# A change to a kernel

A Trainium2 kernel in raw Bass. Each change is traced through the code before it is run; then its result is given, and at the end why.

## The inputs

From the reference program:

~~~python
D_MODEL = 1024
BATCH = 1
SEQ = 512
DEPTH = 1
D_MIX = D_MODEL
MLSTM_WIDTH = D_MIX // 2
N_MLSTM_HEADS = 4
HEAD_DIM = MLSTM_WIDTH // N_MLSTM_HEADS
POOL_WIDTH = D_MIX - MLSTM_WIDTH
POOL_WINDOWS = (2, 4, 8, 16)
N_POOL_GROUPS = len(POOL_WINDOWS)
POOL_GROUP_DIM = POOL_WIDTH // N_POOL_GROUPS
CONV_WIDTH = 4
CHUNK = 64
D_FF = 2816
EPS = 1e-6
OFF_QK = 0
OFF_V = 2 * MLSTM_WIDTH
OFF_O = 3 * MLSTM_WIDTH
OFF_G = 4 * MLSTM_WIDTH
OFF_P = OFF_G + 2 * N_MLSTM_HEADS
D_IN_PROJ = OFF_P + POOL_WIDTH
kernel_name = "hymba_mlstm_pool_macaron"
_drawn_inputs = setup_inputs
def setup_inputs(seed: int = 0) -> dict:
    key = jax.random.key(seed)
    ks = jax.random.split(key, 24)
    nrm = lambda k, shape, scale: jax.random.normal(k, shape, jnp.float32) * scale
    gain = lambda k, shape: 1.0 + 0.1 * jax.random.normal(k, shape, jnp.float32)
    col_scale = jnp.ones((D_IN_PROJ,), jnp.float32).at[OFF_G:OFF_P].set(0.1)
    w_in = nrm(ks[5], (DEPTH, D_MODEL, D_IN_PROJ), D_MODEL ** -0.5) * col_scale
    b_i = nrm(ks[6], (DEPTH, N_MLSTM_HEADS), 0.1)
    b_f = jnp.linspace(3.0, 6.0, N_MLSTM_HEADS, dtype=jnp.float32)[None, :] + nrm(ks[7], (DEPTH, N_MLSTM_HEADS), 0.1)
    return {
        "x": nrm(ks[0], (BATCH, SEQ, D_MODEL), 1.0),
        "ffn1_norm": gain(ks[1], (DEPTH, D_MODEL)),
        "ffn1_w_gate": nrm(ks[2], (DEPTH, D_MODEL, D_FF), D_MODEL ** -0.5),
        "ffn1_w_up": nrm(ks[3], (DEPTH, D_MODEL, D_FF), D_MODEL ** -0.5),
        "ffn1_w_down": nrm(ks[4], (DEPTH, D_FF, D_MODEL), D_FF ** -0.5),
        "mix_norm": gain(ks[8], (DEPTH, D_MODEL)),
        "w_in": w_in,
        "b_gates": jnp.concatenate([b_i, b_f], axis=-1),
        "conv_w": nrm(ks[9], (DEPTH, CONV_WIDTH, 2 * MLSTM_WIDTH), CONV_WIDTH ** -0.5),
        "conv_b": nrm(ks[10], (DEPTH, 2 * MLSTM_WIDTH), 0.01),
        "mh_norm": gain(ks[11], (DEPTH, MLSTM_WIDTH)),
        "pool_w": nrm(ks[12], (DEPTH, N_POOL_GROUPS, POOL_GROUP_DIM, POOL_GROUP_DIM), POOL_GROUP_DIM ** -0.5),
        "pool_scale": gain(ks[13], (DEPTH, POOL_WIDTH)),
        "w_out": nrm(ks[14], (DEPTH, D_MIX, D_MODEL), D_MIX ** -0.5),
        "ffn2_norm": gain(ks[15], (DEPTH, D_MODEL)),
        "ffn2_w_gate": nrm(ks[16], (DEPTH, D_MODEL, D_FF), D_MODEL ** -0.5),
        "ffn2_w_up": nrm(ks[17], (DEPTH, D_MODEL, D_FF), D_MODEL ** -0.5),
        "ffn2_w_down": nrm(ks[18], (DEPTH, D_FF, D_MODEL), D_FF ** -0.5),
        "final_norm": gain(ks[19], (D_MODEL,)),
    }
def setup_inputs(seed=0):
    import zlib
    import numpy as np
    out = dict(_drawn_inputs(seed))
    spreads = {}
    factors = {'conv_b': 24.57}
    for name, (base, spread) in spreads.items():
        noise = np.random.default_rng([zlib.crc32(name.encode()), seed]).standard_normal(out[name].shape)
        drawn = base * np.exp(spread * noise) if base else spread * noise
        out[name] = __import__('jax').numpy.asarray(drawn.astype(out[name].dtype))
    for name, factor in factors.items():
        out[name] = (out[name] * factor).astype(out[name].dtype)
    return out
~~~

## The kernel

This version passes the check below. Parts that the changes do not touch are left out, as marked.

~~~python
from contextlib import ExitStack
import numpy as np
import concourse.bass as bass
from concourse import mybir
F32 = mybir.dt.float32
F32R = mybir.dt.float32r
I32 = mybir.dt.int32
ALU = mybir.AluOpType
ACT = mybir.ActivationFunctionType
P = 128
T = 512
D = 1024
KD = D // P
FF = 2816
FB = FF // P
HEADS = 4
TB = T // P
EPS = 1e-6
ROOT_EPS = 1e-3
K_SCALE = float(P) ** -0.5
WINDOWS = (2, 4, 8, 16)
MAXWIN = 16
TINY = 1e-37
RSQRT_SEED = float(0x5F1FFFF9)
RSQRT_A, RSQRT_B = 0.703952253, 2.38924456
UNIT = 8 * P
SLOTS = 4
RAWS = 2
DN_UNITS = 3
PLAIN = (4, 2)
NSP = (FB - PLAIN[0], FB - PLAIN[1])
SB = (0, NSP[0])
UPP1 = 0
DN1 = UPP1 + 2 * PLAIN[0]
MIX = DN1 + DN_UNITS * KD
QK_UNIT = [MIX + i for i in (1, 2, 3, 4, 6, 7, 9, 10)]
V_UNIT = [MIX + i for i in (5, 8, 11, 12)]
O_UNIT = MIX + 13
PL_UNIT = O_UNIT + HEADS
WO_UNIT = PL_UNIT + HEADS
UPP2 = WO_UNIT + KD
DN2 = UPP2 + 2 * PLAIN[1]
N_UNITS = DN2 + DN_UNITS * KD
SUP = (N_UNITS, N_UNITS + 2 * NSP[0])
AFTER = (DN1, DN2)
N_ROWS = N_UNITS + 2 * (NSP[0] + NSP[1])
PLAIN_BANKS = ((0, 1), (2, 3), (4, 5), (6, 1))
HALF = T // 2
KH = KD // 2
# ... lines 50 to 56 stand in the diff
STEPS = 10
LAST_STEPS = 4
IDLE = 4
FIRST_DVE = 5
HSTEPS = STEPS + 1
MEAN_AT = (4, 5, 4, 4, 4)
V_GAIN = 0
V_CONVW = V_GAIN + 4 * KD
V_CONVB = V_CONVW + 4 * KD
V_MH = V_CONVB + KD
V_PSC = V_MH + HEADS
V_BG = V_PSC + HEADS
V_MEAN_D = V_BG + 1
V_MEAN_H = V_MEAN_D + 1
V_INV = V_MEAN_H + 1
V_EPS = V_INV + HEADS * MAXWIN
N_VEC = V_EPS + 1
S_OFF = {0: 0, 1: 512, 3: 896, 2: 1024}
S_COLS = 1280
def build_layer(nc, weights, pool_w, x_t, vecs, consts, neg_rows, root_rows, norm_rows, out):
    ctx = ExitStack()
    with ctx:
        def sb(name, shape, dt=F32):
            return ctx.enter_context(nc.sbuf_tensor(name, shape, dt))
        def sem(name):
            return ctx.enter_context(nc.semaphore(name))
        raw = sb("raw", [P, RAWS, UNIT])
        sums = sb("sums", [P, 4, T])
        w_hi = sb("w_hi", [P, SLOTS, UNIT], F32R)
        w_lo = sb("w_lo", [P, SLOTS, UNIT], F32R)
        x = sb("x", [P, KD, T])
        xg_hi = sb("xg_hi", [P, KD, T], F32R)
        xg_lo = sb("xg_lo", [P, KD, T], F32R)
        act_hi = sb("act_hi", [P, FB, T], F32R)
        act_lo = sb("act_lo", [P, FB, T], F32R)
        QK, VB, SC, PO, PW = 0, 8, 12, 15, 17
        work = sb("work", [P, 5, T])
        rinv = sb("rinv", [P, T])
        vec = sb("vec", [P, N_VEC])
        ident = sb("ident", [P, P])
        ones = sb("ones", [P, P])
        mask = sb("mask", [P, P])
        rcol = sb("rcol", [P, TB])
        ycol = sb("ycol", [P, TB])
        tcol = sb("tcol", [P, TB])
# ... lines 102 to 108 left out
        with ExitStack() as ffn_only:
            xe_hi = ffn_only.enter_context(nc.sbuf_tensor("xe_hi", [P, 3, KH, HALF], F32R))
            xe_lo = ffn_only.enter_context(nc.sbuf_tensor("xe_lo", [P, 3, KH, HALF], F32R))
# ... lines 112 to 118 left out
        ps = ctx.enter_context(nc.psum_tensor("ps", [P, 8, T], F32))
# ... lines 120 to 122 left out
        g_half = (work[:, 0, 0:HALF], work[:, 0, HALF:T])
        u_half = (work[:, 1, 0:HALF], work[:, 1, HALF:T])
        p1_sb = (work[:, 2, 0:HALF], work[:, 2, HALF:T])
        p5_sb = (work[:, 3, 0:HALF], work[:, 3, HALF:T])
        u2_sb = (work[:, 4, 0:HALF], work[:, 4, HALF:T])
        b1_sb = sums[:, 1]
        tt = sums[:, 2:4].rearrange("p a n -> p (a n)")
        ps_a = ps[:, 7, 0:HALF]
        ps_b = (ps[:, 4, 0:HALF], ps[:, 5, 0:HALF])
        ps_c = (ps[:, 6, 0:HALF], ps[:, 0, 0:HALF])
# ... lines 133 to 135 left out
        y_half = [t[:].rearrange("p k n -> p (k n)").rearrange("p (d n) -> p d n", n=HALF) for t in (sums, raw)]
# ... lines 137 to 149 left out
        v_bank = (0, 7, 5, 6)
        def proj_bank(i):
            return (1 + i) % 2
        raw_in = [sem(f"raw_in{i}") for i in range(RAWS)]
        x_in = [sem(f"x_in{i}") for i in range(KD)]
        first_in = [sem(f"first_in{i}") for i in range(KD)]
        vec_in, const_in, pw_in, stored = sem("vec_in"), sem("const_in"), sem("pw_in"), sem("stored")
        zero_hi, first_hi, first_lo = sem("zero_hi"), sem("first_hi"), sem("first_lo")
        early_hi, early_lo, half_used = sem("early_hi"), sem("early_lo"), sem("half_used")
        hi_made, lo_made, unit_used = sem("hi_made"), sem("lo_made"), sem("unit_used")
        x_new, xhi_made, xg_made = sem("x_new"), sem("xhi_made"), sem("xg_made")
        sq_made, ssq_made, ssq_zero = sem("sq_made"), sem("ssq_made"), sem("ssq_zero")
        ms_made, rep_made, rinv_made = sem("ms_made"), sem("rep_made"), sem("rinv_made")
        col_step = sem("col_step")
        gate_scaled, silu_made = sem("gate_scaled"), sem("silu_made")
        prod_made, act_hi_made, act_made = sem("prod_made"), sem("act_hi_made"), sem("act_made")
        b1_made, t_step, t_hi_made, te_made, b11_made = sem("b1_made"), sem("t_step"), sem("t_hi_made"), sem("te_made"), sem("b11_made")
        blk_in = [sem(f"blk_in{i}") for i in range(4)]
        s_made = {i: sem(f"s{i}_made") for i in (1, 2, 3, 4)}
        f_hi = {i: sem(f"f_hi{i}") for i in PLACE}
        f_lo = {i: sem(f"f_lo{i}") for i in PLACE}
        p_done = {i: sem(f"p_done{i}") for i in PLACE}
        p1_copied, p5_copied, u2_copied = sem("p1_copied"), sem("p5_copied"), sem("u2_copied")
        c11_made, c12_made, c22_made = sem("c11_made"), sem("c12_made"), sem("c22_made")
        y_scaled = sem("y_scaled")
        u_made, conv0, conv_step, conv_done = sem("u_made"), sem("conv0"), sem("conv_step"), sem("conv_done")
        qk_silu, qk_hi_made, qk_made = sem("qk_silu"), sem("qk_hi_made"), sem("qk_made")
        g_sum = sem("g_sum")
        g_dve, g_act, cm_made, cols_made = sem("g_dve"), sem("g_act"), sem("cm_made"), sem("cols_made")
        v_hi_made, v_made = sem("v_hi_made"), sem("v_made")
        o_scaled, o_made = sem("o_scaled"), sem("o_made")
        neg_out = sem("neg_out")
        neg_made, r_diag_made, e_made = sem("neg_made"), sem("r_diag_made"), sem("e_made")
        r_in = [sem(f"r_in{i}") for i in range(2)]
        sc_made, p_made, p_hi_made, p_split = sem("sc_made"), sem("p_made"), sem("p_hi_made"), sem("p_split")
        ks_step, ks_made = sem("ks_step"), sem("ks_made")
        num_made, sqn_made, t1_made, ms_h = sem("num_made"), sem("sqn_made"), sem("t1_made"), sem("ms_h")
        hcol_step, h_turned, hm_made = sem("hcol_step"), sem("h_turned"), sem("hm_made")
        half_made, qsq_made = sem("half_made"), sem("qsq_made")
        norm_turned, norm_out, norm_in = sem("norm_turned"), sem("norm_out"), sem("norm_in")
        turn_made, root_out, root_in = sem("turn_made"), sem("root_out"), [sem(f"root_in{i}") for i in range(2)]
        mix_hi_made, mix_made = sem("mix_hi_made"), sem("mix_made")
        pu_made, win_step, pool_step, pool_done = sem("pu_made"), sem("win_step"), sem("pool_step"), sem("pool_done")
        pool_hi_made, pool_made, pm_made = sem("pool_hi_made"), sem("pool_made"), sem("pm_made")
        pw_hi_made, pw_made, pmx_hi, pmx_made = sem("pw_hi_made"), sem("pw_made"), sem("pmx_hi"), sem("pmx_made")
# ... lines 195 to 200 stand in the diff
            return vec[:, col:col + 1]
        def f32(ap):
            return ap.bitcast(F32)
        def gate_columns(unit, part):
            return unit.rearrange("p (k n) -> p k n", n=P)[:, :, part * P // 2:(part + 1) * P // 2]
        def plain_x(k, part):
            spare, own = (act_hi, xg_hi) if part == 0 else (act_lo, xg_lo)
            return spare[:, XP + k] if k < KH else own[:, k]
        def factor(i, par, p):
            h = PLACE[i] + (par if i == 4 else 0)
            s = (AFTER[p] + h // 2) % SLOTS
            at = slice((h % 2) * T, (h % 2 + 1) * T)
            return w_hi[:, s, at], w_lo[:, s, at]
        def block_of(p, j):
            return raw[:, (AFTER[p] + j // 2) % RAWS, (j % 2) * T:(j % 2 + 1) * T]
        def first_w(tensor, k):
            return tensor[:, 0:SLOTS, k * P:(k + 1) * P]
        def first_high(k):
            if k == 0:
                return zero_hi, 1
            return (first_hi, k) if k < KD - SLOTS else (hi_made, k - KD + SLOTS + 1)
        def loads_of(n):
            return n // RAWS - 1
        @block.sync
        def _(sp):
            def load(n, k):
                sp.dma_start(raw[:, k % RAWS], weights[bass.ds(n, 1)].rearrange("a p n -> p (a n)")
                             ).then_inc(raw_in[k % RAWS], 16)
            for k in range(KD):
                if k == 0:
                    sp.dma_start(x[:, k], x_t[k * P:(k + 1) * P]).then_inc(x_in[k], 16)
                sp.dma_start(first4[:, k], weights[k // 2, :, (k % 2) * T:(k % 2 + 1) * T]).then_inc(first_in[k], 16)
                if k > 0:
                    sp.dma_start(x[:, k], x_t[k * P:(k + 1) * P]).then_inc(x_in[k], 16)
            load(SLOTS, SLOTS)
            load(SLOTS + 1, SLOTS + 1)
            def load_block(p, s, j):
                n = SUP[p] + 2 * s + j // 2
                at = slice((j % 2) * T, (j % 2 + 1) * T)
                sp.dma_start(block_of(p, j), weights[bass.ds(n, 1), :, at].rearrange("a p n -> p (a n)")
                             ).then_inc(blk_in[j], 16)
            def strassen_blocks(p):
                q = AFTER[p]
                sp.wait_ge(lo_made, q - 1)
                load_block(p, 0, 0)
# ... lines 246 to 273 left out
            def spread_norm(i):
# ... lines 275 to 278 left out
                sp.dma_start(rinv[:], norm_rows[i:i + 1].partition_broadcast(P)).then_inc(norm_in, 16)
# ... lines 280 to 282 left out
                sp.dma_start(r_all[h % 2], neg_rows[h:h + 1].partition_broadcast(P)).then_inc(r_in[h % 2], 16)
            def unit(n):
                sp.wait_ge(lo_made, n - RAWS + 1)
                load(n, n)
            units(DN1 + RAWS, MIX + 6)
            spread_norm(0)
            units(MIX + 6, MIX + 15)
            sp.wait_ge(neg_made, 1)
            sp.dma_start(neg_rows, neg_m).then_inc(neg_out, 16)
            sp.wait_ge(neg_out, 16)
            spread_row(0)
            unit(MIX + 15)
            unit(MIX + 16)
            sp.wait_ge(qk_made, 2 * HEADS)
            spread_row(1)
            sp.wait_ge(e_made, 1)
            spread_row(2)
            unit(MIX + 17)
            unit(MIX + 18)
            sp.wait_ge(e_made, 2)
            spread_row(3)
            def spread_root(h):
                sp.wait_ge(turn_made, h + 1)
                sp.dma_start(root_rows[h].rearrange("(b p) -> b p", p=P), turned[0:TB]).then_inc(root_out, 16)
                sp.wait_ge(root_out, 16 * (h + 1))
                if h >= 2:
                    sp.wait_ge(hm_made, h - 1)
                sp.dma_start(root[:, h % 2], root_rows[h:h + 1].partition_broadcast(P)).then_inc(root_in[h % 2], 16)
            spread_root(0)
            unit(MIX + 19)
            spread_root(1)
            unit(MIX + 20)
            spread_root(2)
            unit(MIX + 21)
            unit(MIX + 22)
            spread_root(3)
            units(MIX + 23, DN2)
            strassen_blocks(1)
            units(DN2 + RAWS, N_UNITS)
            for a in range(2):
                for i, (d, n) in enumerate(LAST_STORES if a == 1 else STORES):
                    if a == 1:
                        sp.wait_ge(y_made, i + 1)
                    else:
                        sp.wait_ge(yb_made, min(d + n, FIRST_DVE))
# ... lines 328 to 334 stand in the diff
                pe.matmul(acc, hi, m_hi, start=first, stop=False)
                pe.matmul(acc, hi, m_lo, start=False, stop=False)
                return pe.matmul(acc, lo, m_hi, start=False, stop=last)
            def weight(n, tile):
                s = n % SLOTS
                return w_hi[:, s, tile * P:(tile + 1) * P], w_lo[:, s, tile * P:(tile + 1) * P]
            def column_block(n, seen, acc, before=None, m_hi=xg_hi, m_lo=xg_lo, plain=False, halves=False):
                if halves:
                    pe.wait_ge(early_lo, 1)
                else:
                    pe.wait_ge(lo_made, seen + 1)
                for k in range(KD):
                    if halves and k == KH:
                        pe.wait_ge(lo_made, seen + 1)
                    if before is not None:
                        before(k)
                    hi, lo = (plain_x(k, 0), plain_x(k, 1)) if plain else (m_hi[:, k], m_lo[:, k])
                    mm = three_passes(acc, *weight(n, k), hi, lo, k == 0, k == KD - 1)
                mm.then_inc(unit_used, 1)
            def first_units():
                for k in range(KD - 1):
                    pe.wait_ge(xhi_made, k + 1)
                    pe.wait_ge(*first_high(k))
                    for n in range(SLOTS):
                        pe.matmul(ps[:, n], weight(n, k)[0], plain_x(k, 0), start=k == 0, stop=False)
                    pe.wait_ge(*((first_lo, k + 1) if k < KD - SLOTS else (lo_made, k - KD + SLOTS + 1)))
                    for n in range(SLOTS):
                        pe.matmul(ps[:, n], weight(n, k)[1], plain_x(k, 0), start=False, stop=False)
                    pe.wait_ge(xg_made, k + 1)
                    for n in range(SLOTS):
                        mm = pe.matmul(ps[:, n], weight(n, k)[0], plain_x(k, 1), start=False, stop=False)
                        if k == KH - 1 and n == 0:
                            mm.then_inc(half_used, 1)
                pe.wait_ge(const_in, 16 * 3)
                for k in range(KD - 1, KD):
                    pe.wait_ge(xg_made, k + 1)
                    pe.wait_ge(lo_made, k - KD + SLOTS + 1)
                    mean_columns(0)
                    for n in range(SLOTS):
                        mm = three_passes(ps[:, n], *weight(n, k), plain_x(k, 0), plain_x(k, 1), False, True)
                        mm.then_inc(unit_used, 1)
            def spread_columns(dst, blocks):
                for tb in blocks:
                    mm = pe.matmul(dst[:, tb * P:(tb + 1) * P], ycol[:, tb:tb + 1].broadcast_to([P, P]), ident[:],
                                   start=True, stop=True)
# ... lines 380 to 386 left out
            def replicate(stage):
                pe.wait_ge(col_step, STEPS * (stage + 1))
                spread_columns(ps_rep, range(TB)).then_inc(rep_made, 1)
            def turn_norm(stage):
                pe.wait_ge(col_step, STEPS * (stage + 1))
                pe.transpose(ps[0:TB, 7, 0:P], ycol[:], ident[:]).then_inc(rep_made, 1)
            def ffn_up(base, p, stage, mean_at, rep_at):
# ... lines 394 to 412 left out
                def moving(i, k):
# ... lines 414 to 416 left out
                    at = slice(HALF, T) if i in (3, 5) else slice(0, HALF)
# ... lines 418 to 487 left out
            def last_blocks():
# ... lines 489 to 507 left out
                def spread_half(a):
                    pe.wait_ge(col_step, STEPS * 4 + LAST_STEPS * a)
                    spread_columns(ps[:, 6], range(2 * a, 2 * a + 2)).then_inc(rep_made, 1)
# ... lines 511 to 514 left out
                for a in range(2):
                    at = slice(a * HALF, (a + 1) * HALF)
                    for f in range(FB):
# ... lines 518 to 524 left out
                        mm = three_passes(ps[:, 3 + 2 * a, 0:HALF], *weight(n, f % KD), act_hi[:, f, at], act_lo[:, f, at],
# ... lines 526 to 686 left out
            for _ in range(WARMUPS):
                pe.matmul(ps_rep[:, 0:HALF], zeros[:, 0:P], zeros[:, 0:HALF], start=True, stop=True)
# ... lines 689 to 697 left out
        def _(act):
            act.dma_start(vec[:], vecs).then_inc(vec_in, 16)
            act.preload_act_table_set("silu_and_others")
            def split_hi(k, seen, loads, first=False):
# ... lines 702 to 704 left out
                if k == MIX:
                    act.activation(gate_columns(w_hi[:, k % SLOTS], 0), gate_columns(raw[:, k % RAWS], 0), ACT.Copy
                                   ).then_inc(hi_made, 1)
                else:
                    act.activation(w_hi[:, k % SLOTS], raw[:, k % RAWS], ACT.Copy).then_inc(hi_made, 1)
            def prep_x(d, stage):
# ... lines 711 to 714 left out
                if stage < 3:
                    hi = xg_hi[:, d] if stage == 1 else plain_x(d, 0)
                    act.activation(hi, x[:, d], ACT.Copy, scale=scalar_of(V_GAIN + stage * KD + d)
# ... lines 718 to 723 left out
            def terms_first(p, k):
                if k > 0:
                    act.wait_ge(t_step, 4 * (p * KH + k))
                act.activation(b1_sb, x[:, k], ACT.Copy, scale=scalar_of(V_GAIN + 2 * p * KD + k)).then_inc(b1_made, 1)
            def terms_hi(p, k):
                act.wait_ge(t_step, 4 * (p * KH + k) + 1)
                act.activation(xg_hi[:, k, HALF:T], tt[:, 0:HALF], ACT.Copy).then_inc(t_hi_made, 1)
                act.wait_ge(t_step, 4 * (p * KH + k) + 4)
                act.activation(xe_hi[:, :, k], tt[:, HALF:].rearrange("p (a n) -> p a n", n=HALF), ACT.Copy
                               ).then_inc(t_hi_made, 1)
            def own_block(p):
                act.wait_ge(xg_made, KD * 2 * p + KH)
                act.activation(xg_hi[:, 0:KH, 0:HALF], f32(act_hi[:, XP:FB, 0:HALF]), ACT.Copy).then_inc(b11_made, 1)
                act.activation(xg_lo[:, 0:KH, 0:HALF], f32(act_lo[:, XP:FB, 0:HALF]), ACT.Copy).then_inc(b11_made, 1)
            def ffn_up(base, p, stage):
                q = AFTER[p]
                def hi_of(i, s, par):
# ... lines 741 to 748 left out
                    act.activation(factor(i, par, p)[0], src, ACT.Copy).then_inc(f_hi[i], 1)
# ... lines 750 to 752 left out
                def act_high(f):
                    act.wait_ge(prod_made, f + (p * FB + 1))
                    hi = act_hi[:, bass.ds(f, 1)].rearrange("p a n -> p (a n)")
                    act.activation(hi, u_full, ACT.Copy).then_inc(act_hi_made, 1)
                def split_after(j):
# ... lines 758 to 763 left out
                    act.activation(w_hi[:, n % SLOTS], raw[:, n % RAWS], ACT.Copy).then_inc(hi_made, 1)
                def iteration(s, par, head=False, tail=False):
                    act.wait_ge(p_done[1], s + (SB[p] + 1))
                    act.activation(p1_sb[par], ps_b[par], ACT.Copy).then_inc(p1_copied, 1)
# ... lines 768 to 772 left out
                    act.activation(p5_sb[par], ps_c[par], ACT.Copy).then_inc(p5_copied, 1)
# ... lines 774 to 784 left out
                    act.activation(u2_sb[par], ps_b[par], ACT.Copy).then_inc(u2_copied, 1)
# ... lines 786 to 801 left out
                if p == 0:
# ... lines 803 to 805 left out
                    act.activation(w_hi[:, 0, 0:T], raw[:, 0, 0:T], ACT.Copy).then_inc(early_hi, 1)
# ... lines 807 to 812 left out
                    act.activation(w_hi[:, 0, T:], raw[:, 0, T:], ACT.Copy).then_inc(hi_made, 1)
# ... lines 814 to 845 left out
                    silu(PLAIN[p] - 1)
                    hi_of(7, 0, 0)
                    hi_of(4, 0, 0)
                    act_high(PLAIN[p] - 1)
                iteration(0, 0, head=True)
                iteration(1, 1)
                with act.Fori(1, NSP[p] // 2 - 1) as it:
                    iteration(it * 2, 0)
                    iteration(it * 2 + 1, 1)
                iteration(NSP[p] - 2, 0)
                iteration(NSP[p] - 1, 1, tail=True)
                silu(FB - 1)
                split_after(2)
                act_high(FB - 1)
                split_after(3)
            def out_blocks(base, per, stage):
                for d in range(KD):
                    for i in range(per):
                        n = base + per * d + SLOTS + i
                        if n < N_UNITS:
                            split_hi(n, n, loads_of(n))
                    if stage == 3 and d == KD - 1:
                        last_gains()
                        continue
                    prep_x(d, stage)
                    square_x(d, stage)
                    if stage == 2 and d >= KH:
                        if d == KH:
                            own_block(1)
                        else:
                            terms_hi(1, d - KH - 1)
                        terms_first(1, d - KH)
                    if stage == 3:
                        act.wait_ge(sq_made, KD * stage + d - FIRST_SQ + 1)
                        act.activation(x[:, d], x[:, d], ACT.Copy, scale=scalar_of(V_GAIN + 3 * KD + d)
                                       ).then_inc(gained, 1)
            def last_gains():
                for a in range(2):
                    at = slice(a * HALF, (a + 1) * HALF)
                    act.wait_ge(last_sq, a + 1)
                    if a == 1:
                        act.wait_ge(ms_made, 5)
                        act.activation(acol[:, 2:4], ps_rep[:, 2:4], ACT.Sqrt, bias=vec[:, V_EPS:V_EPS + 1]
                                       ).then_inc(root_made, 1)
                    act.activation(x[:, KD - 1, at], x[:, KD - 1, at], ACT.Copy,
# ... lines 891 to 896 stand in the diff
                    act.wait_ge(root_out, 16 * HEADS)
                act.activation((turned, mask)[i][0:TB], ps[0:TB, 7, 0:P], ACT.Copy).then_inc(norm_turned, 1)
            def mixer():
                nxt = [MIX + SLOTS]
                def split_next():
                    split_hi(nxt[0], nxt[0], loads_of(nxt[0]))
                    nxt[0] += 1
                split_next()
                act.preload_act_table_set("natural_log_exp_and_others")
                turn_norm_out(0)
                fr = slice(32, 32 + HEADS)
                act.wait_ge(g_dve, 1)
                act.activation(arena[fr, 1], arena[fr, 0], ACT.Abs, bias=vec[fr, V_BG:V_BG + 1]).then_inc(g_act, 1)
                act.wait_ge(g_act, 1)
                act.activation(arena[fr, 1], arena[fr, 1], ACT.Exp, scale=-1.0).then_inc(g_act, 1)
                act.wait_ge(g_act, 2)
                act.activation(arena[fr, 1], arena[fr, 1], ACT.Ln, bias=ones[fr, 0:1]).then_inc(g_act, 1)
                def finish_qk(i):
                    h, is_k = i // 2, i % 2
                    act.wait_ge(conv_done, i + 1)
                    act.activation(work[:, 2 + i % 2], work[:, 2 + i % 2], ACT.Silu).then_inc(qk_silu, 1)
                    act.wait_ge(qk_silu, i + 1)
                    act.activation(act_hi[:, QK + h + HEADS * is_k], work[:, 2 + i % 2], ACT.Copy,
                                   scale=K_SCALE if is_k else 1.0).then_inc(qk_hi_made, 1)
                pending = None
                for n in range(MIX + 1, V_UNIT[2]):
                    if n in QK_UNIT:
                        i = QK_UNIT.index(n)
                        act.wait_ge(u_made, i + 1)
                        if i >= 2:
                            act.wait_ge(qk_made, i - 1)
                        b = i // 2 + HEADS * (i % 2)
                        act.activation(work[:, 2 + i % 2], work[:, i % 2], ACT.Identity,
                                       bias=scalar_of(V_CONVB + b), scale=scalar_of(V_CONVW + 4 * b + 3)
                                       ).then_inc(conv0, 1)
                    else:
                        finish_qk(pending)
                        pending = None
                    split_next()
                    if pending is not None:
                        finish_qk(pending)
                    pending = i if n in QK_UNIT else None
                finish_qk(pending)
                act.preload_act_table_set("exp_and_others")
# ... lines 941 to 961 left out
                def probs_hi(h):
# ... lines 963 to 965 left out
                    act.activation(p_hi, probs, ACT.Copy).then_inc(p_hi_made, 1)
# ... lines 967 to 977 left out
                def turn_out(h):
# ... lines 979 to 983 left out
                    act.activation(turned[0:TB], ps[0:TB, 7, 0:P], ACT.Copy).then_inc(turn_made, 1)
                def mixed_hi(h):
                    act.wait_ge(hm_made, h + 1)
                    act.wait_ge(half_made, 1)
                    act.activation(act_hi[:, QK + h], t1[h % 2], ACT.Copy, scale=half_mh[:, h:h + 1]
                                   ).then_inc(mix_hi_made, 1)
                def pool_hi(i):
# ... lines 991 to 993 left out
                    act.activation(act_hi[:, PO + i % 2], pool_sums[i % 2][(HEADS - i) % 2], ACT.Copy).then_inc(pool_hi_made, 1)
                def pool_mixed_hi(i):
                    g = HEADS - 1 - i
                    act.wait_ge(pm_made, i + 1)
                    act.activation(act_hi[:, QK + HEADS + g], ps[:, 2 + i % 2], ACT.Copy,
                                   scale=scalar_of(V_PSC + g)).then_inc(pmx_hi, 1)
                weights_of(0)
                for tb in range(TB):
                    act.wait_ge(unit_used, V_UNIT[3] + 1)
                    act.activation(act_hi[:, VB + tb], ps[:, v_bank[tb]], ACT.Copy, scale=rcol[:, tb:tb + 1]
# ... lines 1004 to 1009 left out
                act.activation(act_hi[:, PW], arena[:, 4], ACT.Copy).then_inc(pw_hi_made, 1)
# ... lines 1011 to 1045 left out
            for k in range(KD):
                if k == 0:
                    act.wait_ge(vec_in, 16)
                else:
                    act.wait_ge(first_in[k], 16)
                    act.activation(first_w(w_hi, k), first4[:, k].rearrange("p (a n) -> p a n", n=P), ACT.Copy
# ... lines 1052 to 1064 left out
        def _(pool):
# ... lines 1066 to 1068 left out
            pool.wait_ge(const_in, 16 * 3)
            pool.wait_ge(unit_used, DN1 + 1)
            pool.dma_start(arena[:, 4], pool_w).then_inc(pw_in, 16)
            def masked_rows(h):
                pool.wait_ge(r_in[h % 2], 16 * (h // 2 + 1))
                if h == 0:
                    pool.wait_ge(cols_made, 1)
                else:
                    pool.wait_ge(e_made, h)
                for S in range(TB):
                    at = slice(S * P, (S + 1) * P)
                    ins = pool.tensor_tensor(r_diag[:, at], r_all[h % 2][:, at], mask[:], ALU.add)
                ins.then_inc(r_diag_made, 1)
            def key_sums(h):
                pool.wait_ge(p_made, h + 1)
                if h >= 1:
                    pool.wait_ge(num_made, h)
                pool.tensor_copy(key_sum[:, 0:P], probs[:, 0:P])
                pool.tensor_tensor(key_sum[:, P:T], probs[:, P:T], probs[:, S_OFF[1]:S_OFF[1] + 3 * P],
                                   ALU.add).then_inc(ks_step, 1)
                for S in (2, 3):
                    pool.wait_ge(ks_step, (TB - 2) * h + S - 1)
                    add = pool.tensor_tensor(key_sum[:, S * P:T], key_sum[:, S * P:T],
                                             probs[:, S_OFF[S]:S_OFF[S] + T - S * P], ALU.add)
                    add.then_inc(ks_step if S == 2 else ks_made, 1)
            masked_rows(0)
            for h in range(HEADS):
                if h + 1 < HEADS:
                    masked_rows(h + 1)
                key_sums(h)
            win = 0
            for i in range(HEADS):
                g = HEADS - 1 - i
                pool.wait_ge(pu_made, i + 1)
                src = pool_u[i % 2]
                for s in range(g + 1):
                    dst = pool_sums[i % 2][s % 2]
                    sh = 1 << s
                    if s > 0:
                        pool.wait_ge(win_step, win)
                    pool.tensor_copy(dst[:, 0:sh], src[:, 0:sh])
                    pool.tensor_tensor(dst[:, sh:T], src[:, sh:T], src[:, 0:T - sh], ALU.add).then_inc(win_step, 1)
                    win += 1
                    src = dst
            pool.wait_ge(last_rinv, 1)
# ... lines 1114 to 1119 stand in the diff
                dve.wait_ge(hi_made, seen + 1)
                if k == MIX:
                    dve.tensor_tensor(gate_columns(w_hi[:, k % SLOTS], 1), gate_columns(raw[:, k % RAWS], 0),
                                      f32(gate_columns(w_hi[:, k % SLOTS], 0)), ALU.subtract).then_inc(lo_made, 1)
                else:
                    dve.tensor_tensor(w_lo[:, k % SLOTS], raw[:, k % RAWS], f32(w_hi[:, k % SLOTS]),
                                      ALU.subtract).then_inc(lo_made, 1)
            def split_xg(d, stage):
                dve.wait_ge(xhi_made, KD * stage + d + 1)
                hi, lo = (xg_hi[:, d], xg_lo[:, d]) if stage == 1 else (plain_x(d, 0), plain_x(d, 1))
                dve.scalar_tensor_tensor(lo, x[:, d], scalar_of(V_GAIN + stage * KD + d),
                                         f32(hi), ALU.mult, ALU.subtract).then_inc(xg_made, 1)
            def add_square(d, stage):
                n = KD * stage + d
                dve.wait_ge(sq_made, n - FIRST_SQ + 1)
                if d == 0:
                    dve.wait_ge(ssq_zero, stage)
                else:
                    dve.wait_ge(ssq_made, n)
                dve.tensor_tensor(ssq, ssq, sq[n % 2], ALU.add).then_inc(ssq_made, 1)
            def clear_squares(stage):
                dve.wait_ge(ms_made, stage)
                dve.memset(ssq, 0.0).then_inc(ssq_zero, 1)
            def rsqrt(step, count, c=slice(0, TB)):
                def then(ins):
                    nonlocal count
                    ins.then_inc(step, 1)
                    count += 1
                    dve.wait_ge(step, count)
                then(dve.tensor_scalar(ycol[:, c].bitcast(I32), acol[:, c].bitcast(I32), -0.5, RSQRT_SEED, ALU.mult, ALU.add))
                then(dve.scalar_tensor_tensor(tcol[:, c], ycol[:, c], -RSQRT_A, acol[:, c], ALU.mult, ALU.mult))
                then(dve.tensor_tensor(tcol[:, c], tcol[:, c], ycol[:, c], ALU.mult))
                then(dve.scalar_tensor_tensor(ycol[:, c], tcol[:, c], RSQRT_A * RSQRT_B, ycol[:, c], ALU.add, ALU.mult))
                then(dve.tensor_tensor(tcol[:, c], acol[:, c], ycol[:, c], ALU.mult))
                then(dve.tensor_tensor(tcol[:, c], tcol[:, c], ycol[:, c], ALU.mult))
                then(dve.tensor_scalar(bcol[:, c], tcol[:, c], 0.375, -1.25, ALU.mult, ALU.add))
                then(dve.tensor_tensor(bcol[:, c], bcol[:, c], tcol[:, c], ALU.mult))
                then(dve.scalar_tensor_tensor(ycol[:, c], bcol[:, c], 1.875, ycol[:, c], ALU.add, ALU.mult))
                return count
            def inverse_rms(stage, c=slice(0, TB)):
                base = STEPS * stage
                dve.wait_ge(ms_made, stage + 1)
                dve.tensor_scalar(acol[:, c], ps_rep[:, c], EPS, None, ALU.add).then_inc(col_step, 1)
                dve.wait_ge(col_step, base + 1)
                done = rsqrt(col_step, base + 1, c)
# ... lines 1165 to 1169 left out
            def take_rinv(stage):
                dve.wait_ge(rep_made, stage + 1)
                dve.tensor_copy(rinv[:], ps_rep).then_inc(rinv_made, 1)
                dve.wait_ge(rinv_made, 1 + stage // 2)
            def terms(p, k):
                at = 4 * (p * KH + k)
                far = scalar_of(V_GAIN + 2 * p * KD + KH + k)
                b11, b12 = b1_sb[:, 0:HALF], b1_sb[:, HALF:T]
                x21, x22 = x[:, KH + k, 0:HALF], x[:, KH + k, HALF:T]
                t1, t3, t2, t4 = (tt[:, i * HALF:(i + 1) * HALF] for i in range(4))
# ... lines 1180 to 1188 left out
            def terms_lo(p, k):
                dve.wait_ge(t_hi_made, 2 * (p * KH + k) + 1)
                dve.tensor_tensor(xg_lo[:, k, HALF:T], tt[:, 0:HALF], f32(xg_hi[:, k, HALF:T]),
# ... lines 1192 to 1194 left out
                dve.tensor_tensor(xe_lo[:, :, k], tt[:, HALF:].rearrange("p (a n) -> p a n", n=HALF),
                                  f32(xe_hi[:, :, k]), ALU.subtract).then_inc(te_made, 1)
            def ffn_up(base, p, stage):
# ... lines 1198 to 1229 left out
                def plain_gate(f):
# ... lines 1231 to 1233 left out
                    dve.tensor_tensor(g_full, ps[:, PLAIN_BANKS[f][0]], rinv[:], ALU.mult).then_inc(gate_scaled, 1)
# ... lines 1235 to 1240 left out
                def gate(s, par):
# ... lines 1242 to 1246 left out
                    dve.tensor_tensor(g_full, g_full, rinv[:], ALU.mult).then_inc(gate_scaled, 1)
# ... lines 1248 to 1368 left out
            def out_blocks(base, per, stage, acc_of, scaled):
                for d in range(KD if stage < 3 else KD - 1):
# ... lines 1371 to 1375 left out
                    if scaled:
                        dve.tensor_tensor(work[:, d % 2], acc_of(d), rinv[:], ALU.mult).then_inc(y_scaled, 1)
# ... lines 1378 to 1396 left out
            def mixer():
# ... lines 1398 to 1406 left out
                def gates_in():
# ... lines 1408 to 1413 left out
                    dve.tensor_tensor(arena[0:36, 0], arena[0:36, 1], rinv[0:36, :], ALU.mult).then_inc(g_dve, 1)
# ... lines 1415 to 1445 left out
                def scaled(i):
                    dve.wait_ge(unit_used, QK_UNIT[i] + 1)
                    dve.tensor_tensor(work[:, i % 2], ps[:, qk_bank[i % 3]], rinv[:], ALU.mult).then_inc(u_made, 1)
# ... lines 1449 to 1481 left out
                def gate(h):
                    dve.wait_ge(unit_used, O_UNIT + h + 1)
                    dve.tensor_tensor(gate_of[h % 2], ps[:, proj_bank(h)], rinv[:], ALU.mult).then_inc(o_scaled, 1)
# ... lines 1485 to 1523 left out
                def pool_in(i):
                    dve.wait_ge(unit_used, PL_UNIT + i + 1)
                    dve.tensor_tensor(pool_u[i % 2], ps[:, proj_bank(HEADS + i)], rinv[:], ALU.mult).then_inc(pu_made, 1)
                def pool_mean(i):
                    g = HEADS - 1 - i
                    u, s, dst = pool_u[i % 2], pool_sums[i % 2][g % 2], pool_sums[i % 2][(g + 1) % 2]
                    dve.wait_ge(win_step, sum(HEADS - k for k in range(i + 1)))
# ... lines 1531 to 1598 left out
                pool_lo(2)
                pool_mixed_lo(1)
                pool_lo(3)
                split_next()
                pool_mixed_lo(2)
                pool_mixed_lo(3)
                clear_squares(2)
                assert nxt[0] == WO_UNIT + SLOTS
            def last_rms(c):
                count = STEPS * 4
                def then(ins):
                    nonlocal count
                    ins.then_inc(col_step, 1)
                    count += 1
                    dve.wait_ge(col_step, count)
                dve.wait_ge(root_made, 1)
                then(dve.reciprocal(ycol[:, c], acol[:, c]))
                then(dve.scalar_tensor_tensor(tcol[:, c], ps_rep[:, c], EPS, ycol[:, c], ALU.add, ALU.mult))
                then(dve.scalar_tensor_tensor(bcol[:, c], tcol[:, c], -0.5, ycol[:, c], ALU.mult, ALU.mult))
                then(dve.scalar_tensor_tensor(ycol[:, c], bcol[:, c], 1.5, ycol[:, c], ALU.add, ALU.mult))
                assert count == STEPS * 4 + LAST_STEPS
            def last_block():
                d = KD - 1
                for a in range(2):
                    at = slice(a * HALF, (a + 1) * HALF)
                    dve.wait_ge(last_made, a + 1)
                    dve.tensor_tensor(work[:, 0, at], ps[:, 3 + 2 * a, 0:HALF], rinv[:, at], ALU.mult).then_inc(y_scaled, 1)
                    dve.wait_ge(y_scaled, 2 * KD + a)
                    dve.scalar_tensor_tensor(x[:, d, at], work[:, 0, at], 0.5, x[:, d, at],
                                             ALU.mult, ALU.add).then_inc(last_x, 1)
                    dve.wait_ge(last_x, a + 1)
                    if a == 0:
                        dve.wait_ge(ssq_made, 4 * KD - 2)
                    dve.tensor_tensor(sq[1][:, at], x[:, d, at], x[:, d, at], ALU.mult).then_inc(last_sq, 1)
                    if a == 0:
                        inverse_rms(3, slice(0, 2))
                    else:
                        last_rms(slice(2, 4))
                    dve.wait_ge(rep_made, 4 + a)
                    if a == 0:
                        dve.tensor_copy(rinv[:, at], ps[:, 6, at]).then_inc(last_rinv, 1)
                        for k in range(FIRST_DVE):
                            dve.wait_ge(gained, k + 1)
                            dve.tensor_tensor(y_half[a][:, k], x[:, k, at], ps[:, 6, at], ALU.mult).then_inc(yb_made, 1)
                for d, n in LAST_STORES:
                    dve.wait_ge(gained, d + n if d + n < KD else KD + 1)
                    dve.tensor_tensor(y_half[1][:, d:d + n], x[:, d:d + n, at],
                                      ps[:, 6:7, at].broadcast_to([P, n, HALF]), ALU.mult).then_inc(y_made, 1)
            dve.memset(zeros[:, 0:HALF], 0.0).then_inc(zeros_made, 1)
            dve.wait_ge(first_in[0], 16)
            dve.tensor_copy(first_w(w_hi, 0), first4[:, 0].rearrange("p (a n) -> p a n", n=P)).then_inc(zero_hi, 1)
            for k in range(KD):
                dve.wait_ge(*first_high(k))
                dve.tensor_tensor(first_w(w_lo, k), first4[:, k].rearrange("p (a n) -> p a n", n=P), f32(first_w(w_hi, k)),
                                  ALU.subtract).then_inc(first_lo if k < KD - SLOTS else lo_made, 1)
                if k == 0:
                    dve.wait_ge(vec_in, 16)
                split_xg(k, 0)
                if k >= 2:
                    add_square(k - 1, 0)
            add_square(KD - 1, 0)
            ffn_up(UPP1, 0, 0)
            out_blocks(DN1, DN_UNITS, 1, lambda d: ps[:, 2 + d % 2], True)
            mixer()
            out_blocks(WO_UNIT, 1, 2, lambda d: ps[:, 4 + d % 4], False)
            ffn_up(UPP2, 1, 2)
            out_blocks(DN2, DN_UNITS, 3, lambda d: ps[:, 2 + d % 2], True)
            last_block()
def _blocks(w):
    rows, cols = w.shape
    return w.reshape(rows // P, P, cols // P, P).transpose(2, 1, 0, 3).reshape(cols // P, P, rows)
def _blocks_by_k(units):
    n = len(units)
    by_k = units.reshape(n, P, KD, P).transpose(2, 1, 0, 3)
    return by_k.reshape(KD // 2, 2, P, n * P).transpose(0, 2, 1, 3).reshape(KD // 2, P, 2 * n * P)
def kernel(**inputs):
    import concourse.bacc as bacc
    from concourse.bass_utils import run_bass_kernel_spmd
    a = {k: np.asarray(v) for k, v in inputs.items()}
    def ffn(p, plain):
        gate, up = _blocks(a[p + "_w_gate"][0]), _blocks(a[p + "_w_up"][0])
        both = np.stack([gate, up], 1).reshape(2 * FB, P, UNIT)
        down = np.zeros((KD, P, DN_UNITS, UNIT), np.float32)
        down.reshape(KD, P, DN_UNITS * UNIT)[:, :, :FF] = _blocks(a[p + "_w_down"][0])
        down = down.transpose(0, 2, 1, 3).reshape(DN_UNITS * KD, P, UNIT)
        return both[:2 * plain], down, both[2 * plain:]
    def mixer():
        w = a["w_in"][0]
        half = D // 2
        gates = np.zeros((D, P), np.float32)
        gates[:, 0:HEADS] = w[:, 4 * half:4 * half + HEADS]
        gates[:, 32:32 + HEADS] = w[:, 4 * half + HEADS:4 * half + 2 * HEADS]
        yield _blocks(gates)
        q, k = _blocks(w[:, 0:half]), _blocks(w[:, half:2 * half])
        qk = np.stack([q, k], 1).reshape(2 * HEADS, P, UNIT)
        v = w[:, 2 * half:3 * half].reshape(4, 2, P, half).transpose(0, 2, 1, 3).reshape(4, P, UNIT)
# ... lines 1695 to 1719 left out
        at = V_INV + MAXWIN * g
# ... lines 1721 to 1727 left out
    out = nc.dram_tensor("out", (2, P, KD, HALF), F32, kind="ExternalOutput").ap()
# ... lines 1729 to 1734 left out
~~~

## The check

Each version is built for the chip and then run in the instruction-level simulator with its race detector on. The run must end, and the outputs must be finite and agree with the reference within bounds. A version can fail by a data race, a semaphore race, a deadlock, NaN or inf, wrong values, a read of memory that it has not written, or a refusal by the build. The simulator fills memory that was never written with NaN and refuses most reads of bytes that still belong to an earlier tile. The race detector takes semaphore waits and drains, with what follows from them, as order. Queue order serves between TensorE's matmuls and transposes, except in the row-tile case below; on another engine it does not order a compute instruction's write after an earlier compute instruction's read, whatever the distance. It also counts as data races, when nothing orders them, two engines on one PSUM bank and 32-partition quadrant, reads included; two matmuls from different row tiles of one tiling mode into one bank and quadrant; and two Pool instructions in which different Q7 cores both read or both write the same 16 partitions, the cores being counted from each operand's start partition. A wait on an engine's compute instruction covers its earlier compute instructions. Most reads of SBUF or PSUM bytes last written under another tensor's name are refused, padding included.

## Change 1, to the kernel above

~~~diff
--- before.py
+++ after.py
@@ -50,7 +50,8 @@
 PLACE = {1: 0, 5: 1, 6: 2, 2: 3, 7: 4, 4: 5, 3: 7}
 T_OF = {7: 0, 6: 1, 4: 2}
 STORES = ((0, 2), (2, 2), (4, 2), (6, 1), (7, 1))
-LAST_STORES = ((0, 1), (1, 1), (2, 2), (4, 2), (6, 2))
+LAST_STORES = ((0, 1), (1, 1), (2, 2), (6, 2))
+POOL_STORE = (4, 2)
 FIRST_SQ = 1
 WARMUPS = 4
 SUMW = 64
@@ -195,6 +196,7 @@
         zeros_made, y_made = sem("zeros_made"), sem("y_made")
         last_made, last_x, last_sq = sem("last_made"), sem("last_x"), sem("last_sq")
         gained, last_rinv, ya_made = sem("gained"), sem("last_rinv"), sem("ya_made")
+        half_rinv = sem("half_rinv")
         yb_made, root_made = sem("yb_made"), sem("root_made")
         block = ctx.enter_context(nc.Block())
         def scalar_of(col):
@@ -328,7 +330,10 @@
                         if d + n > FIRST_DVE:
                             sp.wait_ge(ya_made, d + n - FIRST_DVE)
                     sp.dma_start(out[a, :, d:d + n], y_half[a][:, d:d + n]).then_inc(stored, 16)
-            sp.wait_ge(stored, 16 * (len(STORES) + len(LAST_STORES)))
+            d, n = POOL_STORE
+            sp.wait_ge(ya_made, KD - FIRST_DVE + n)
+            sp.dma_start(out[1, :, d:d + n], y_half[1][:, d:d + n]).then_inc(stored, 16)
+            sp.wait_ge(stored, 16 * (len(STORES) + len(LAST_STORES) + 1))
         @block.tensor
         def _(pe):
             def three_passes(acc, hi, lo, m_hi, m_lo, first, last):
@@ -891,6 +896,8 @@
                                    scale=scalar_of(V_GAIN + 4 * KD - 1)).then_inc(gained, 1)
                     if a == 0:
                         act.preload_act_table_set("sqrt_and_others")
+                act.wait_ge(rep_made, 5)
+                act.activation(rinv[:, HALF:T], ps[:, 6, HALF:T], ACT.Copy).then_inc(half_rinv, 1)
             def turn_norm_out(i):
                 act.wait_ge(rep_made, i + 2)
                 if i >= 1:
@@ -1114,6 +1121,10 @@
             for d in range(FIRST_DVE, KD):
                 pool.wait_ge(gained, d + 1)
                 pool.tensor_tensor(y_half[0][:, d], x[:, d, 0:HALF], rinv[:, 0:HALF], ALU.mult).then_inc(ya_made, 1)
+            pool.wait_ge(half_rinv, 1)
+            for d in range(POOL_STORE[0], sum(POOL_STORE)):
+                pool.wait_ge(gained, d + 1)
+                pool.tensor_tensor(y_half[1][:, d], x[:, d, HALF:T], rinv[:, HALF:T], ALU.mult).then_inc(ya_made, 1)
         @block.vector
         def _(dve):
             def split_lo(k, seen):
~~~

### Trace

1. The diff, hunk by hunk.
   - Hunk 1: `LAST_STORES` loses `(4, 2)` and now has four entries, (0,1), (1,1), (2,2), (6,2). `POOL_STORE = (4, 2)` is new.
   - Hunk 2: a new semaphore `half_rinv`.
   - Hunk 3 (sync): after the store loops, a wait on `ya_made` at KD - FIRST_DVE + n, a DMA of `y_half[1][:, 4:6]` to `out[1]`, and a final `stored` count with one more term.
   - Hunk 4 (scalar): at the end of `last_gains`, a wait on `rep_made` 5, then a Copy from PSUM bank 6, columns 256 to 511, into `rinv[:, HALF:T]`, which increments `half_rinv`.
   - Hunk 5 (pool): after the first-half products, a wait on `half_rinv`, then d = 4 and 5 write `y_half[1][:, d]` from `x` and `rinv`, incrementing `ya_made`.

2. Store coverage and counts. The old last list covered d 0, 1, 2-3, 4-5, 6-7. The new list covers 0, 1, 2-3, 6-7, and the pool covers 4-5, so all eight blocks are stored once. `stored`: 5 + 4 + 1 = 10 DMAs, and the wait is for 16 * 10. These agree.

3. `y_made`. The DVE loop `for d, n in LAST_STORES` increments `y_made` four times, and sync waits for i + 1 = 1, 2, 3, 4. The block written at trip i is the one stored at trip i, since both use one list. The last DVE trip is (6, 2): d + n = 8 is not below KD, so it waits for `gained` 9. That matches seven increments for d 0 to 6 and two from `last_gains`.

4. `ya_made`. For a = 0 the sync waits are d + n - 5: (4,2) gives 1, (6,1) gives 2, (7,1) gives 3. Pool increments for d = 5, 6, 7 bring 1, 2, 3, and the new products bring 4 and 5. The new wait is 8 - 5 + 2 = 5. Every increment comes from one Pool queue in sequence, and value 5 needs both new products. The semaphore has one producing engine, and no printed line clears it.

5. Could the added ACT wait deadlock? `rep_made` 5 comes from `spread_half(1)`, which waits for `col_step` 40 + 4 = 44. Those steps come from `last_rms`, which waits for `root_made` 1. ACT issues that in the a = 1 trip of `last_gains`, ahead of the added wait. ACT also issues `gained` 8 and 9 before it. Pool's first-half products need `gained` 8 and `last_rinv`, neither of which depends on the new copy. There is no cycle in the printed lines.

6. Is overwriting `rinv[:, HALF:T]` ordered after its readers? The last DVE reader of that half is the a = 1 scaling in `last_block`, `dve.tensor_tensor(work[:, 0, at], ps[:, 5, 0:HALF], rinv[:, at], ALU.mult)`. It increments `y_scaled`, which DVE waits for, and `last_rms` comes later. PE waits for those `col_step` values before `rep_made` 5, so ACT's write comes after. Pool's earlier reads use columns 0 to 255 only, disjoint from ACT's write.

7. The Pool product for d = 4: `x[:, 4, HALF:T]` after `gained` 5; for d = 5 after `gained` 6. ACT finished those scalings before its own `half_rinv` increment in any case. All operands are SBUF and fp32, so the engine's lack of a PSUM path does not matter. `rinv` was written under its own name by ACT before `half_rinv`. The two products write different columns, and each core handles its own 16 partitions from the same start partition.

8. Does `y_half[1]`, a view of `raw`, still have readers when Pool writes it? [P, 2, 1024] viewed as [P, 8, 256] puts d = 4, 5 at slot 1, columns 0 to 511. The weight splits by ACT and DVE that read `raw` precede the final block. Pool's wait on ACT's `half_rinv` covers earlier ACT work. Through `rep_made` 5 and the `col_step` increments it covers earlier DVE work. DVE's own writes to `y_half[1]` go to other d. The bytes are disjoint.

9. Who else uses PSUM bank 6 around the new ACT copy? PE writes it in `spread_half(1)`, closed by `rep_made` 5. DVE's a = 0 reads of `ps[:, 6, 0:256]` are issued ahead of the a = 1 chain, whose `col_step` increments reach ACT through PE, so they are finished.

10. The a = 1 reads on DVE remain. DVE passes `dve.wait_ge(rep_made, 4 + a)` = 5 and then runs, for each entry of `LAST_STORES`,
   `dve.tensor_tensor(y_half[1][:, d:d + n], x[:, d:d + n, at], ps[:, 6:7, at].broadcast_to([P, n, HALF]), ...)`.
   First trip: (0, 1), wait `gained` 1, long since met; it reads bank 6, columns 256 to 511, all 128 partitions. Third trip: (2, 2), `gained` 4, also met. Last: (6, 2), `gained` 9, which ACT gave before its Copy.
   ACT passes the same `rep_made` 5 and reads `ps[:, 6, HALF:T]` on the same 128 partitions.
   Is there a line ordering either against the other? DVE never waits on `half_rinv`; only Pool does. ACT waits on neither `y_made` nor anything DVE increments after `rep_made` 5. `gained` 9 precedes the Copy, so DVE's waiting for it says nothing about the Copy's completion. The question stays open in both directions.

11. Are two reads enough to fail? The Trainium skill's PSUM page says that ScalarE and VectorE accessing one bank and 32-partition quadrant together raise a collision, read against read included, on any columns. The check counts the same pair as a data race. The pair here shares bank 6 and all four quadrants, and one increment releases both engines, so they are likely to overlap as well as being unordered.

12. Does the `sqrt_and_others` table matter to the Copy? Copy appears in every set per the Trainium skill's activation page, so the values would be right. The output is fp32 SBUF and the input is fp32 PSUM, both legal for ACT. Nothing in the additions fails the build.

13. Weighing. Counts, coverage, `raw`, `rinv` and the wait chains hold. The one fault is the ACT Copy out of bank 6 beside DVE's four final products out of bank 6. Both start from `rep_made` 5 with no wait between them, and every schedule lacks the order. The forecast is a data race reported as a PSUM bank conflict, met before any value could differ.

Verdict before the run: it fails with a data race (chance of passing: 4 in 100).

### Result

The version failed with a data race.

~~~text
PsumBankConflict: PSUM bank conflict (core 0): DVE READ(ps) and the earlier Activation READ(ps) both use PSUM bank 6, partitions 0-31, and nothing orders them: the earlier instruction is Activation instruction #750 and engine DVE is only synchronized with Activation instructions through #748.
Prior Instruction I-4649 : ACT Activation wait:S[rep_made]>=5 out=[dt.float32@rinv_set+256:[[512, 128], [1, 256]]] in=[dt.float32@ps_set+3328:[[4096, 128], [1, 256]], 0, 1, 0] func=ActivationFunctionType.Copy  update:S[half_rinv]++1
Current Instruction I-6467 : DVE TensorTensor wait:S[gained]>=1 out=[dt.float32@raw_set:[[2048, 128], [1, 256]]] in=[dt.float32@x_set+256:[[4096, 128], [1, 256]], dt.float32@ps_set+3328:[[4096, 128], [1, 256]]] op=AluOpType.mult  update:S[y_made]++1
~~~

## Trying a fix

Step 10 found it: ACT #750 is the Copy into `rinv[:, HALF:T]`, DVE I-6467 the trip (0, 1); both read offset 3328 = 6 * 512 + 256, and DVE's order stops at #748. One DVE wait on `half_rinv` before the loop orders all four trips.

~~~diff
--- before.py
+++ after.py
@@ -1652,4 +1652,5 @@
                             dve.wait_ge(gained, k + 1)
                             dve.tensor_tensor(y_half[a][:, k], x[:, k, at], ps[:, 6, at], ALU.mult).then_inc(yb_made, 1)
+                dve.wait_ge(half_rinv, 1)
                 for d, n in LAST_STORES:
                     dve.wait_ge(gained, d + n if d + n < KD else KD + 1)
~~~

All four DVE reads of bank 6 now start after the Copy has finished, and the Copy already follows DVE's earlier reads through `rep_made` 5. No cycle appears: the Copy needs only `rep_made` 5, whose `col_step` 44 DVE supplies before the new wait. No count changes. What remains is a fault hidden behind the first, in the Pool products' writes to `raw` or their store; steps 4, 7 and 8 make that unlikely. Chance of passing: 93 in 100.

The patched version passed the check.

The pass confirms that DVE's wait on `half_rinv` closes the conflict in the simulator; the patched version was not run on a chip. It cures the fault and keeps the whole change, giving up the overlap of the Copy with the four products. A `y_made` 4 wait before the Copy would order them the other way.

## Why change 1 failed

The rule that decides the case stands in the check and in the Trainium skill's PSUM page: two engines on one bank and 32-partition quadrant conflict unless an order keeps them apart, reads included. Before the change, DVE alone read the second half of bank 6 there, so its products needed no order against another reader of the bank.

The fault is real on a chip when the two reads overlap: the page reports that the hardware does not arbitrate, and that colliding readers mostly get wrong data.

The trace in hindsight. The forecast before the first run was right. Step 10 decided it, by tracing both engines to `rep_made` 5 and noting that `gained` 9 precedes the Copy; step 11 supplied the read-against-read rule. The recount gives 5 + 4 + 1 = 10 stores, `ya_made` 3 + 2 = 5, `gained` 7 + 2 = 9 and `col_step` 40 + 4 = 44, as steps 2 to 5 have them.

Step 8 rests partly on left-out splits of `raw`, and step 5 on the printed lines of `spread_half`, `last_rms` and `last_gains`, with the calls of `spread_half` left out. The patched version keeps ACT's overwrite of `rinv[:, HALF:T]` and Pool's products, so its pass settles, for the simulator, the order that step 6 gives for that write, the store counts and Pool's writes into `y_half[1]`.

To carry over. When a change adds a PSUM access on another engine, list every access by the other engines to that bank and quadrant, reads included, and require that waits or drains, direct or through a third engine, order each pair, even if both only read.
